# A change to a kernel

A Trainium2 kernel in Tile. Each change is traced through the code before it is run; then its result is given, and at the end why.

## The inputs

From the reference program:

~~~python
D_MODEL = 1024
BATCH = 1
SEQ = 4096
DEPTH = 1
CHUNK = 64
N_MIXERS = 2
N_POOL_LAYERS = (DEPTH + N_MIXERS - 1) // N_MIXERS
N_GLA_LAYERS = DEPTH // N_MIXERS
POOL_WIDTH = D_MODEL
POOL_WINDOWS = (2, 4, 8, 16)
POOL_GROUPS = len(POOL_WINDOWS)
POOL_GROUP_DIM = POOL_WIDTH // POOL_GROUPS
GLA_HEADS = 4
GLA_KEY_WIDTH = D_MODEL // 2
GLA_VALUE_WIDTH = D_MODEL
GLA_HEAD_K = GLA_KEY_WIDTH // GLA_HEADS
GLA_HEAD_V = GLA_VALUE_WIDTH // GLA_HEADS
GLA_GATE_RANK = 16
GLA_GATE_NORMALIZER = 16.0
GLA_IN_WIDTH = 2 * GLA_KEY_WIDTH + 2 * GLA_VALUE_WIDTH + GLA_GATE_RANK
RMS_EPS = 1e-6
kernel_name = "hybrid_pool_gla_streaming_trunk"
_drawn_inputs = setup_inputs
def setup_inputs(seed: int = 0) -> dict:
    key = jax.random.key(seed)
    ks = jax.random.split(key, 16)
    nrm = jax.random.normal
    f32 = jnp.float32
    NP, NG = N_POOL_LAYERS, N_GLA_LAYERS
    return {
        "x": nrm(ks[0], (BATCH, SEQ, D_MODEL), f32),
        "norm_w": 1.0 + 0.02 * nrm(ks[1], (DEPTH, D_MODEL), f32),
        "pool_in_w": nrm(ks[2], (NP, D_MODEL, 2 * POOL_WIDTH), f32) * D_MODEL ** -0.5,
        "pool_group_w": nrm(ks[3], (NP, POOL_GROUPS, POOL_GROUP_DIM, POOL_GROUP_DIM), f32) * POOL_GROUP_DIM ** -0.5,
        "pool_group_b": 0.02 * nrm(ks[4], (NP, POOL_GROUPS, POOL_GROUP_DIM), f32),
        "pool_scale": 1.0 + 0.1 * nrm(ks[5], (NP, POOL_WIDTH), f32),
        "pool_out_w": nrm(ks[6], (NP, POOL_WIDTH, D_MODEL), f32) * POOL_WIDTH ** -0.5,
        "gla_in_w": nrm(ks[7], (NG, D_MODEL, GLA_IN_WIDTH), f32) * D_MODEL ** -0.5,
        "gla_gk_w": nrm(ks[8], (NG, GLA_GATE_RANK, GLA_KEY_WIDTH), f32) * GLA_GATE_RANK ** -0.5,
        "gla_gk_b": 0.02 * nrm(ks[9], (NG, GLA_KEY_WIDTH), f32),
        "gla_head_norm_w": 1.0 + 0.02 * nrm(ks[10], (NG, GLA_HEAD_V), f32),
        "gla_out_w": nrm(ks[11], (NG, GLA_VALUE_WIDTH, D_MODEL), f32) * GLA_VALUE_WIDTH ** -0.5,
        "final_norm_w": 1.0 + 0.02 * nrm(ks[12], (D_MODEL,), f32),
    }
def setup_inputs(seed=0):
    import zlib
    import numpy as np
    out = dict(_drawn_inputs(seed))
    spreads = {}
    factors = {'norm_w': 3.958, 'pool_group_b': 5.392, 'final_norm_w': 2.888}
    for name, (base, spread) in spreads.items():
        noise = np.random.default_rng([zlib.crc32(name.encode()), seed]).standard_normal(out[name].shape)
        drawn = base * np.exp(spread * noise) if base else spread * noise
        out[name] = __import__('jax').numpy.asarray(drawn.astype(out[name].dtype))
    for name, factor in factors.items():
        out[name] = (out[name] * factor).astype(out[name].dtype)
    return out
~~~

## The kernel

This version passes the check below.

~~~python
from collections import deque
from contextlib import ExitStack
import numpy as np
import concourse.bass as bass
import concourse.tile as tile
from concourse import mybir
from concourse._compat import with_exitstack
F32 = mybir.dt.float32
F32R = mybir.dt.float32r
AF = mybir.ActivationFunctionType
ALU = mybir.AluOpType
P = 128
D = 1024
S = 4096
H = 512
TB = 1024
NB = S // TB
NK = D // P
TO = 512
NBO = S // TO
TH = TO // 2
HIST = 16
NS = 11
NV = 8
EPS = 1e-6
P1, P2, P3, P4, P5, P6, P7 = range(1, 8)
ORDER_IN = (P1, P2, P6, P7, P5, P4, P3)
ORDER_OUT = (P1, P7, P6, P2, P5, P4, P3)
class Slots:
    clock = 0
    def __init__(self, tiles):
        self.free = deque((0, t) for t in tiles)
        self.used = {}
    def age(self):
        return self.free[0][0] if self.free else float("inf")
    def take(self, view):
        _, t = self.free.popleft()
        ap = view(t)
        self.used[id(ap)] = (ap, t)
        return ap
    def give(self, ap):
        _, t = self.used.pop(id(ap))
        Slots.clock += 1
        self.free.append((Slots.clock, t))
@with_exitstack
def kernel_body(
    ctx: ExitStack,
    tc: tile.TileContext,
    x: bass.AP,
    xt: bass.AP,
    in_w: bass.AP,
    wut: bass.AP,
    group_w: bass.AP,
    cols: bass.AP,
    inv_count: bass.AP,
    eye: bass.AP,
    out_w: bass.AP,
    final_w: bass.AP,
    out: bass.AP,
):
    nc = tc.nc
    const = ctx.enter_context(tc.tile_pool(name="const", bufs=1))
    mem = ctx.enter_context(tc.tile_pool(name="mem", bufs=1))
    small = ctx.enter_context(tc.tile_pool(name="small", bufs=2))
    psum = ctx.enter_context(tc.tile_pool(name="psum", bufs=1, space=bass.MemoryType.PSUM))
    dram = ctx.enter_context(tc.tile_pool(name="dram", bufs=1, space=bass.MemoryType.DRAM))
    banks = [psum.tile([P, H], F32, tag=f"bank{i}", name=f"bank{i}") for i in range(8)]
    def new_w(i):
        return [
            mem.tile([P, 2, 2, H], F32R, tag=f"w{i}_{h}", name=f"w{i}_{h}") for h in range(2)
        ]
    w = {i: new_w(i) for i in (P1, P2, P6, P7)}
    ops = [mem.tile([P, 4 * H], F32R, tag=f"op{i}", name=f"op{i}") for i in range(4)]
    st = Slots([mem.tile([P, D], F32, tag=f"st{i}", name=f"st{i}") for i in range(NS)])
    vt = Slots(
        [mem.tile([P, 2 * (HIST + H)], F32, tag=f"vt{i}", name=f"vt{i}") for i in range(NV)]
    )
    def unused_w(*products):
        tiles = [
            mem.tile([P, 4 * H], F32, tag=f"w{i}_{h}", name=f"early{i}_{h}")
            for i in products for h in range(2)
        ]
        return Slots([t[:, j * D : (j + 1) * D] for t in tiles for j in range(2)])
    early, early5 = unused_w(P4, P3), unused_w(P5)
    keep = [3]
    def take(pattern="p (a b) -> p a b", pool=None, **sizes):
        sizes = sizes or {"a": 2}
        if pool is None:
            spare = len(vt.free) > keep[0] or not st.free
            pool = vt if spare and vt.age() < st.age() else st
        return pool.take(lambda t: t[:, 0:D].rearrange(pattern, **sizes))
    def take_v():
        return vt.take(lambda t: t.rearrange("p (a b) -> p a b", a=2))
    def give(ap):
        next(p for p in (st, vt, early, early5) if id(ap) in p.used).give(ap)
    def add(dst, a, b):
        nc.vector.tensor_tensor(out=dst, in0=a, in1=b, op=ALU.add)
    def sub(dst, a, b):
        nc.vector.tensor_tensor(out=dst, in0=a, in1=b, op=ALU.subtract)
    def mul(dst, a, b):
        nc.vector.tensor_tensor(out=dst, in0=a, in1=b, op=ALU.mult)
    def copy(dst, src, func=AF.Copy):
        nc.scalar.activation(dst, src, func)
    def split(dst, src):
        copy(dst[:, 0], src)
        sub(dst[:, 1], src, dst[:, 0].bitcast(F32))
    colt = const.tile([P, 24], F32, name="colt")
    norm_c = [colt[:, k : k + 1] for k in range(NK)]
    bias_c = [colt[:, 8 + k : 9 + k] for k in range(NK)]
    scale_c = [colt[:, 16 + k : 17 + k] for k in range(NK)]
    invt = const.tile([P, 4, HIST], F32, name="invt")
    tails = const.tile([P, 2, 2, HIST], F32, name="tails")
    wvd = [dram.tile([P, 2, H], F32, name=f"wvd{k}") for k in range(4)]
    wbd = {
        i: [dram.tile([P, 2, H], F32, name=f"wbd{i}_{h}") for h in range(2)]
        for i in range(P1, P7 + 1)
    }
    wod = {
        i: [dram.tile([P, 2, H], F32, name=f"wod{i}_{h}") for h in range(2)]
        for i in range(P1, P7 + 1)
    }
    sd = [
        {
            i: [dram.tile([P, 2, H], F32, name=f"sd{b}_{i}_{h}") for h in range(2)]
            for i in (P1, P2, P7, P4)
        }
        for b in range(NB)
    ]
    yd = [dram.tile([P, NK, TO], F32, name=f"yd{b}") for b in range(NBO)]
    rd = [[dram.tile([1, H], F32, name=f"rd{b}_{t}") for t in range(2)] for b in range(NB)]
    def rsqrt(dst, tmp, ms):
        nc.scalar.activation(tmp, ms, AF.Sqrt)
        nc.vector.reciprocal(out=dst, in_=tmp)
        mul(tmp, dst, ms)
        mul(tmp, tmp, dst)
        nc.vector.tensor_scalar(
            out=tmp, in0=tmp, scalar1=-0.5, scalar2=1.5, op0=ALU.mult, op1=ALU.add
        )
        mul(dst, dst, tmp)
    def load_rows(mat, k, c):
        u = take()
        nc.sync.dma_start(
            out=u, in_=mat[k * P : (k + 2) * P, c : c + H].rearrange("(t p) c -> p t c", p=P)
        )
        return u
    def copy_scaled(dst, u, c):
        nc.scalar.activation(dst[:, 0], u, AF.Copy, scale=c)
        nc.vector.scalar_tensor_tensor(
            out=dst[:, 1], in0=u, scalar=c, in1=dst[:, 0].bitcast(F32),
            op0=ALU.mult, op1=ALU.subtract,
        )
    def scale_rows(u, cs):
        for j in range(2):
            nc.scalar.activation(u[:, j], u[:, j], AF.Copy, scale=cs[j])
    def split_scaled(dst, u, cs):
        for j in range(2):
            copy_scaled(dst[:, :, j], u[:, j], cs[j])
    def combine(b11, b21, b12, b22):
        sub(b12, b22, b12)
        add(b11, b12, b11)
        sub(b21, b21, b11)
        t1 = take()
        sub(t1, b22, b11)
        return {P6: b11, P7: b12, P5: t1, P4: b21, P3: b22}
    def pair(cs, h, kh):
        k = 4 * kh + 2 * h
        return cs[k : k + 2]
    def store_weights(dst, h, b11, b21, b12, b22):
        nc.sync.dma_start(out=dst[P1][h], in_=b11)
        nc.sync.dma_start(out=dst[P2][h], in_=b21)
        for i, u in combine(b11, b21, b12, b22).items():
            nc.sync.dma_start(out=dst[i][h], in_=u)
            give(u)
    def make_wb(h):
        g0 = load_rows(in_w, 2 * h, D + H)
        g1 = load_rows(in_w, 4 + 2 * h, D + H)
        v0, v1 = take(), take()
        nc.sync.dma_start(out=v0, in_=wvd[h])
        nc.sync.dma_start(out=v1, in_=wvd[2 + h])
        scale_rows(g0, pair(norm_c, h, 0))
        scale_rows(g1, pair(norm_c, h, 1))
        store_weights(wbd, h, g0, g1, v0, v1)
    def make_wo(h):
        us = {}
        for n in range(2):
            for kh in range(2):
                us[kh, n] = load_rows(out_w, 4 * kh + 2 * h, n * H)
                scale_rows(us[kh, n], pair(scale_c, h, kh))
        store_weights(wod, h, us[0, 0], us[1, 0], us[0, 1], us[1, 1])
    def load_w(src, i):
        for h in range(2):
            u = take()
            nc.sync.dma_start(out=u, in_=src[i][h])
            split(w[i][h], u)
            give(u)
    def load_group_w(q):
        g = take("p (t c) -> p t c", early, t=4)
        for j in range(2):
            c = slice(2 * j, 2 * j + 2)
            nc.sync.dma_start(
                out=g[:, c, :], in_=group_w[2 * q + j].rearrange("(t p) c -> p t c", p=P)
            )
        return g
    def load_wut(q, k, pool):
        r = take("p (k t c) -> p k t c", pool, k=2, t=4)
        nc.sync.dma_start(out=r, in_=wut[q, k : k + 2].rearrange("k p t c -> p k t c"))
        return r
    def fold(q, k, g, r, ps2, o):
        for kk in range(2):
            for j in range(2):
                for t in range(2):
                    mm = nc.tensor.matmul(
                        ps2[kk][:, j * 256 : (j + 1) * 256],
                        r[:, kk, 2 * j + t, :],
                        g[:, 2 * j + t, :],
                        start=(t == 0),
                        stop=(t == 1),
                    )
            with tc.high_priority():
                nc.scalar.activation(o[:, kk], ps2[kk], AF.Copy, scale=norm_c[k + kk])
        give(r)
        return mm
    sums, held = {}, {}
    def load_row(b, half, j, pool=None):
        row = b * TB + (1 - half) * H
        rows = x[row : row + H, :].rearrange("(p j) d -> p j d", j=4)
        u = take("p (a b) -> p a b", pool, a=1)
        nc.sync.dma_start(out=u[:, 0], in_=rows[:, j, :])
        held[b, half, j] = u
    def square_row(b, half, j):
        if j == 0:
            sums[b, half] = small.tile([P, 4], F32, tag="ss", name=f"ss{b}_{half}")
        u = held.pop((b, half, j))
        nc.scalar.activation(
            u[:, 0], u[:, 0], AF.Square, accum_out=sums[b, half][:, j : j + 1]
        )
        give(u)
    def stats(b, half):
        ms = small.tile([P, 4], F32, tag="ms", name=f"ms{b}_{half}")
        nc.vector.tensor_scalar(
            out=ms, in0=sums[b, half], scalar1=1.0 / D, scalar2=EPS, op0=ALU.mult, op1=ALU.add
        )
        tmp = small.tile([P, 4], F32, tag="tmp", name=f"tmp{b}_{half}")
        rs = small.tile([P, 4], F32, tag="rs", name=f"rs{b}_{half}")
        rsqrt(rs, tmp, ms)
        return rs
    def store_rs(b, half, rs):
        nc.sync.dma_start(out=rd[b][half][0].rearrange("(p j) -> p j", j=4), in_=rs)
    def spread_rs(half, rs, after):
        hl = small.tile([P, 2, 4], F32R, tag="hl", name=f"hl{half}")
        split(hl, rs)
        r = w[P7][0]
        for s in range(2):
            nc.vector.tensor_tensor(
                out=r[:, s, 0].rearrange("p (a j) -> p a j", j=4),
                in0=ident.rearrange("p a b -> p (a b)")[:, 0:P].unsqueeze(2).to_broadcast([P, P, 4]),
                in1=hl[:, s].bitcast(F32).unsqueeze(1).to_broadcast([P, P, 4]),
                op=ALU.mult,
            )
        with tc.issue_after(after):
            for s in range(2):
                nc.tensor.matmul(
                    banks[7], ones, r[:, s, 0], start=s == 0, stop=s == 1, skip_group_check=True
                )
        if half == 0:
            rstd[0] = take()
        copy(rstd[0][:, half], banks[7])
    rstd = {}
    def load_rstd(b, half):
        if half == 0:
            rstd[b] = take()
        nc.sync.dma_start(out=rstd[b][:, half], in_=rd[b][half][0].partition_broadcast(P))
    def normalize(b, half, u):
        mul(u, u, rstd[b][:, half].unsqueeze(1).to_broadcast([P, 2, H]))
    xs = [{} for _ in range(NB)]
    turn = [0]
    def next_op(pattern, **sizes):
        t = ops[turn[0] % 4]
        turn[0] += 1
        return t.rearrange(pattern, **sizes)
    def split_halves(us, saved=None):
        ts = []
        for h, u in enumerate(us):
            t = next_op("p (s a b) -> p s a b", s=2, a=2)
            split(t, u)
            if saved is not None:
                nc.scalar.dma_start(out=saved[h], in_=u)
            ts.append(t)
        return ts
    def load_x(b, half, kh):
        us = []
        for h in range(2):
            u = take()
            k = 4 * kh + 2 * h
            nc.sync.dma_start(out=u, in_=xt[2 * b + 1 - half, :, k : k + 2, :])
            us.append(u)
        return us
    def load_saved(b, i):
        us = []
        for h in range(2):
            u = take()
            nc.sync.dma_start(out=u, in_=sd[b][i][h])
            us.append(u)
        return us
    def load_in(q, b, i):
        s = xs[b]
        if i == P1:
            s["11"] = load_saved(b, P1) if q else load_x(b, 0, 0)
        elif i == P2:
            s["12"] = load_saved(b, P2) if q else load_x(b, 0, 1)
        elif i == P6:
            s["21"] = load_saved(b, P7) if q else load_x(b, 1, 0)
            s["22"] = load_saved(b, P4) if q else load_x(b, 1, 1)
    def form_in(q, b, i):
        s = xs[b]
        if i in (P1, P2):
            if q == 0 and b > 0:
                for u in s["11" if i == P1 else "12"]:
                    normalize(b, 0, u)
        elif i == P6:
            s["2"] = [take(pool=early if q == 0 and b == 0 else None) for _ in range(2)]
            for h in range(2):
                if q == 0:
                    sub(s["21"][h], s["11"][h], s["21"][h])
                sub(s["2"][h], s["22"][h], s["21"][h])
        elif i == P5:
            for h in range(2):
                add(s["11"][h], s["2"][h], s["11"][h])
            for u in s.pop("2"):
                give(u)
    def normalize_a2(b):
        for h in range(2):
            normalize(b, 1, xs[b]["21"][h])
            normalize(b, 1, xs[b]["22"][h])
        if b > 0:
            give(rstd.pop(b))
    def split_in(q, b, i):
        s = xs[b]
        key = {P1: "11", P2: "12", P6: "2", P7: "21", P5: "11", P4: "22", P3: "12"}[i]
        raw = q == 0 and b == 0
        unsaved = q == 1 or raw and i in (P1, P2)
        t = split_halves(s[key], None if unsaved else sd[b].get(i))
        if i == P6 and not raw:
            form_s4(b)
        if i not in (P1, P2, P6):
            for u in s.pop(key):
                give(u)
        return t
    def form_s4(b):
        for u, s2 in zip(xs[b]["12"], xs[b]["2"]):
            sub(u, u, s2)
    last_mm = [None]
    def mm3(ps, lt, r, start, stop):
        for n, (a, b) in enumerate(((lt[0], r[0]), (lt[0], r[1]), (lt[1], r[0]))):
            last_mm[0] = nc.tensor.matmul(
                ps, a, b, start=start and n == 0, stop=stop and n == 2, skip_group_check=True
            )
    bank_of = {P1: "x", P2: "x", P6: "y", P5: "y", P3: "y", P7: "v", P4: "v"}
    def product_in(i, t, sets, by_bank):
        ps = sets[bank_of[i]]
        halves = [(h, ct) for h in range(2) for ct in range(4)]
        if by_bank:
            halves = [(h, ct) for ct in range(4) for h in range(2)]
        for h, ct in halves:
            c = slice(ct * P, (ct + 1) * P)
            for kk in range(2):
                mm3(
                    ps[ct],
                    (w[i][h][:, 0, kk, c], w[i][h][:, 1, kk, c]),
                    (t[h][:, 0, kk], t[h][:, 1, kk]),
                    i in (P1, P7) and h == 0 and kk == 0,
                    h == 1 and kk == 1,
                )
    def product_out(i, t, sets):
        ps = sets[bank_of[i]]
        for j in range(2):
            c = slice(j * P, (j + 1) * P)
            for k in range(4):
                wk = w[i][k // 2]
                mm3(
                    ps[j],
                    (t[:, 0, k, c], t[:, 1, k, c]),
                    (wk[:, 0, k % 2], wk[:, 1, k % 2]),
                    i in (P1, P7) and k == 0,
                    k == 3,
                )
    def pool(b, q, half, vs, sgs):
        first = b == 0 and half == 1
        last = b == NB - 1 and half == 0
        end = HIST + H
        for g in range(2):
            grp = 2 * q + g
            win = 2 << grp
            v, sg = vs[g], sgs[g]
            if first:
                nc.vector.memset(v[:, :, 0:HIST], 0.0)
                if win == 2:
                    copy(v[:, :, HIST - 1 : HIST], v[:, :, HIST : HIST + 1])
            else:
                copy(v[:, :, 0:HIST], tails[:, g])
            if not last:
                copy(tails[:, g], v[:, :, H:])
            s = take_v()
            at = HIST
            if win == 2:
                sub(s[:, :, at:], v[:, :, at - 1 : end - 1], v[:, :, at:])
            else:
                lo = HIST - (win - 2)
                add(s[:, :, lo:], v[:, :, lo:end], v[:, :, lo - 1 : end - 1])
                n = 2
                while n < win:
                    lo = HIST - (win - 2 * n)
                    size = end - lo
                    a = at - HIST + lo
                    add(s[:, :, a - n : a - n + size], s[:, :, a : a + size],
                        s[:, :, a - n : a - n + size])
                    at -= n
                    n *= 2
                if first:
                    mul(
                        s[:, :, at : at + HIST], s[:, :, at : at + HIST],
                        invt[:, grp].unsqueeze(1).to_broadcast([P, 2, HIST]),
                    )
                nc.vector.scalar_tensor_tensor(
                    out=s[:, :, at : at + H], in0=s[:, :, at : at + H], scalar=1.0 / win,
                    in1=v[:, :, HIST:], op0=ALU.mult, op1=ALU.subtract,
                )
            for j in range(2):
                nc.vector.scalar_tensor_tensor(
                    out=sg[:, j], in0=s[:, j, at : at + H], scalar=bias_c[2 * grp + j],
                    in1=sg[:, j], op0=ALU.add, op1=ALU.mult,
                )
            nc.sync.dma_start(
                out=yd[2 * b + 1 - half][:, 2 * grp : 2 * grp + 2, :], in_=sg
            )
            give(v)
            give(s)
            give(sg)
    ev = {}
    def cells(us, lo=0):
        return [us[c // 2][:, c % 2, lo:] for c in range(4)]
    def evict_in(b, q, i, sets):
        ps = sets[bank_of[i]]
        raw = q == 0 and b == 0
        if i == P1:
            if raw:
                ev["21"] = [take() for _ in range(2)]
                for c, u in enumerate(cells(ev["21"])):
                    copy(u, ps[c])
            else:
                for c in range(4):
                    copy(sets["y"][c], ps[c])
        elif i == P2:
            ev["11"] = [take() for _ in range(2)]
            for c, u in enumerate(cells(ev["11"])):
                if raw:
                    mul(u, ps[c], rstd[b][:, 0])
                else:
                    copy(u, ps[c], AF.Silu)
            if raw:
                for u in ev["11"]:
                    copy(u, u, AF.Silu)
        elif i == P6:
            if not raw:
                ev["21"] = [take() for _ in range(2)]
            for c, u in enumerate(cells(ev["21"])):
                copy(u, ps[c])
        elif i == P7:
            ev["22"] = [take_v() for _ in range(2)]
            for c, u in enumerate(cells(ev["22"], HIST)):
                copy(u, ps[c])
        elif i == P5:
            for c, u in enumerate(cells(ev["22"], HIST)):
                add(u, ps[c], u)
        elif i == P4:
            for c, u in enumerate(cells(ev["21"])):
                add(u, ps[c], u)
            for u in ev["21"]:
                copy(u, u, AF.Silu)
        else:
            ev["12"] = [take_v() for _ in range(2)]
            for c, u in enumerate(cells(ev["12"], HIST)):
                copy(u, ps[c])
    oxs = [{} for _ in range(NBO)]
    hs = [{} for _ in range(NBO)]
    def load_y(b, half, kh):
        u = take("p (a b) -> p a b", a=4)
        t = (1 - half) * TH
        nc.sync.dma_start(out=u, in_=yd[b][:, 4 * kh : 4 * kh + 4, t : t + TH])
        return u
    def load_h(b, half):
        for j in range(2):
            u = take("p (a b) -> p a b", a=2)
            r = b * TO + (1 - half) * TH + j * P
            nc.sync.dma_start(out=u.rearrange("p a b -> p (a b)"), in_=x[r : r + P, :])
            hs[b][half, j] = u
    def load_o(b, i):
        s = oxs[b]
        if i == P1:
            s["11"] = load_y(b, 0, 0)
        elif i == P7:
            s["21"] = load_y(b, 1, 0)
        elif i == P6:
            s["22"] = load_y(b, 1, 1)
        elif i == P2:
            s["12"] = load_y(b, 0, 1)
            load_h(b, 1)
        elif i == P5:
            load_h(b, 0)
    def split_o(b, i):
        s = oxs[b]
        t = next_op("p (s a b) -> p s a b", s=2, a=4)
        if i == P7:
            s["3"] = take("p (a b) -> p a b", a=4)
            sub(s["3"], s["11"], s["21"])
        elif i == P6:
            add(s["21"], s["21"], s["22"])
            sub(s["11"], s["21"], s["11"])
        elif i == P3:
            sub(s["12"], s["12"], s["11"])
            give(s.pop("11"))
        key = {P1: "11", P7: "3", P6: "11", P2: "12", P5: "21", P4: "22", P3: "12"}[i]
        split(t, s[key])
        if i not in (P1, P6, P2):
            give(s.pop(key))
        return t
    fw = []
    def mean_square(b, half, ss, tag=""):
        n = ss.shape[1]
        ms = small.tile([P, n], F32, tag="ms", name=f"oms{b}_{half}{tag}")
        nc.vector.tensor_scalar(
            out=ms, in0=ss, scalar1=1.0 / D, scalar2=EPS, op0=ALU.mult, op1=ALU.add
        )
        return ms
    def inverse(b, half, ms, tag=""):
        n = ms.shape[1]
        tmp = small.tile([P, n], F32, tag="tmp", name=f"otmp{b}_{half}{tag}")
        rs = small.tile([P, n], F32, tag="rs", name=f"ors{b}_{half}{tag}")
        rsqrt(rs, tmp, ms)
        return rs
    def row_of(b, half, j):
        r = b * TO + (1 - half) * TH + j * P
        return slice(r, r + P)
    def finish(b, half):
        ss = small.tile([P, 2], F32, tag="ss", name=f"oss{b}_{half}")
        us = [hs[b].pop((half, j)) for j in range(2)]
        for j in range(2):
            junk = take("p (a b) -> p a b", a=2)
            nc.scalar.activation(junk, us[j], AF.Square, accum_out=ss[:, j : j + 1])
            give(junk)
        rs = inverse(b, half, mean_square(b, half, ss))
        for j in range(2):
            nc.vector.scalar_tensor_tensor(
                out=us[j], in0=us[j], scalar=rs[:, j : j + 1], in1=fw[0],
                op0=ALU.mult, op1=ALU.mult,
            )
            nc.sync.dma_start(
                out=out[row_of(b, half, j), :], in_=us[j].rearrange("p a b -> p (a b)")
            )
            give(us[j])
    left = {}
    def start_last(b):
        ss = small.tile([P, 2], F32, tag="ss", name=f"lss{b}")
        junk = take()
        for j in range(2):
            u = hs[b][0, j][:, 0]
            nc.scalar.activation(junk[:, j], u, AF.Square, accum_out=ss[:, j : j + 1])
            mul(u, u, fw[0][:, 0])
        left["ms"] = mean_square(b, 0, ss, "l")
        left["junk"] = junk
    def finish_last(b, j):
        u, ms, junk = hs[b].pop((0, j)), left["ms"], left["junk"]
        ss = small.tile([P, 1], F32, tag="ss", name=f"rss{b}_{j}")
        nc.scalar.activation(junk[:, j], u[:, 1], AF.Square, accum_out=ss)
        nc.vector.tensor_scalar(
            out=ss, in0=ss, scalar1=1.0 / D, scalar2=ms[:, j : j + 1], op0=ALU.mult, op1=ALU.add
        )
        rs = inverse(b, 0, ss, f"r{j}")
        rows = row_of(b, 0, j)
        nc.scalar.activation(u[:, 0], u[:, 0], AF.Copy, scale=rs)
        nc.sync.dma_start(out=out[rows, :H], in_=u[:, 0])
        nc.vector.scalar_tensor_tensor(
            out=u[:, 1], in0=u[:, 1], scalar=rs, in1=fw[0][:, 1], op0=ALU.mult, op1=ALU.mult
        )
        nc.sync.dma_start(out=out[rows, H:], in_=u[:, 1])
    def evict_o(b, i, sets):
        ps = sets[bank_of[i]]
        final = b == NBO - 1
        for j in range(2):
            if i == P1:
                copy(sets["y"][j], ps[j])
                continue
            half, n = {P7: (1, 1), P6: (1, 0), P2: (0, 0), P5: (1, 1), P4: (1, 0), P3: (0, 1)}[i]
            u = hs[b][half, j][:, n]
            add(u, ps[j], u)
            if i == P3 and final:
                finish_last(b, j)
        if i == P2 and final:
            start_last(b)
        if i == P4:
            finish(b, 1)
        elif i == P3 and not final:
            finish(b, 0)
    steps = [("a", b, i) for b in range(NB) for i in ORDER_IN]
    steps += [("b", b, i) for b in range(NB) for i in ORDER_IN]
    steps += [("o", b, i) for b in range(NBO) for i in ORDER_OUT]
    split_up = {}
    def step(n):
        return steps[n] if n < len(steps) else (None, 0, 0)
    def load(n):
        kind, b, i = step(n)
        if kind == "o":
            load_o(b, i)
        elif kind:
            load_in(kind == "b", b, i)
    def form(n):
        kind, b, i = step(n)
        if kind in ("a", "b"):
            form_in(kind == "b", b, i)
    def split_step(n):
        kind, b, i = step(n)
        if kind == "o":
            split_up[n] = split_o(b, i)
        elif kind:
            split_up[n] = split_in(kind == "b", b, i)
    def sets_of(kind, b):
        if kind == "o":
            r = 3 * b
            p = [banks[2 * ((r + j) % 4) : 2 * ((r + j) % 4) + 2] for j in range(3)]
            return {"x": p[0], "v": p[1], "y": p[2]}
        return {"x": banks[0:4], "v": banks[0:4], "y": banks[4:8]}
    def run(n):
        kind, b, i = steps[n]
        sets = sets_of(kind, b)
        if kind == "o":
            product_out(i, split_up.pop(n), sets)
            evict_o(b, i, sets)
        else:
            product_in(i, split_up.pop(n), sets, i == P1)
            if n == 1:
                return
            evict_in(b, 0 if kind == "a" else 1, i, sets)
    pending = []
    def pool_later(n):
        kind, b, i = steps[n]
        if i == P4:
            args = (b, 0 if kind == "a" else 1, 1, ev.pop("22"), ev.pop("21"))
            wait = 0 if kind == "a" else 1 if b < NB - 1 else 2
        elif i == P3:
            args = (b, 0 if kind == "a" else 1, 0, ev.pop("12"), ev.pop("11"))
            wait = 1 if kind == "a" else 2 if b < NB - 1 else 5
        else:
            return
        pending.append((n + wait, args))
    def pool_due(n):
        while pending and pending[0][0] <= n:
            pool(*pending.pop(0)[1])
    warm = ops[3][:, 0:H]
    nc.vector.memset(warm.bitcast(F32), 0.0)
    for c in range(12):
        nc.tensor.matmul(
            banks[4 + c % 4], warm[:, 0:P], warm, start=True, stop=True, skip_group_check=True
        )
    nc.scalar.dma_start(out=colt, in_=cols)
    xs[0]["11"] = [take() for _ in range(2)]
    g0 = [take() for _ in range(2)]
    first = [next_op("p (s a b) -> p s a b", s=2, a=2) for _ in range(2)]
    for k in range(4):
        h, kk = divmod(k, 2)
        with tc.high_priority():
            nc.sync.dma_start(out=xs[0]["11"][h][:, kk], in_=xt[1, :, k, :])
            nc.scalar.dma_start(out=g0[h][:, kk], in_=in_w[k * P : (k + 1) * P, D : D + H])
    for k in range(4):
        h, kk = divmod(k, 2)
        split(first[h][:, :, kk], xs[0]["11"][h][:, kk])
        copy_scaled(w[P1][h][:, :, kk], g0[h][:, kk], norm_c[k])
        for ct in range(4):
            c = slice(ct * P, (ct + 1) * P)
            wk = w[P1][h]
            mm3(
                banks[ct], (wk[:, 0, kk, c], wk[:, 1, kk, c]),
                (first[h][:, 0, kk], first[h][:, 1, kk]), k == 0, k == 3,
            )
    load(1)
    g1 = [load_rows(in_w, 4 + 2 * h, D) for h in range(2)]
    ident = take(pool=early)
    nc.sync.dma_start(out=ident.rearrange("p a b -> p (a b)")[:, 0:P], in_=eye)
    ones = w[P7][1][:, 0, 0, 0:P]
    nc.vector.memset(ones.bitcast(F32), 1.0)
    with tc.high_priority():
        evict_in(0, 0, P1, sets_of("a", 0))
    split_step(1)
    for h in range(2):
        split_scaled(w[P2][h], g1[h], pair(norm_c, h, 1))
    for j in range(4):
        load_row(0, 0, j)
    chunks = [(h, 2 * h, 4 + 2 * h) for h in range(2)]
    gw = load_group_w(0)
    ru = {(0, 0): [load_wut(0, k, early5) for k in chunks[0][1:]]}
    for j in range(4):
        square_row(0, 0, j)
    rs = stats(0, 0)
    for j in range(4):
        load_row(0, 1, j)
    ru[0, 1] = [load_wut(0, k, early5) for k in chunks[1][1:]]
    run(1)
    spread_rs(0, rs, last_mm[0].ins)
    for j in range(4):
        square_row(0, 1, j)
    rs = stats(0, 1)
    load(2)
    gw1 = load_group_w(1)
    for h in range(2):
        scale_rows(g0[h], pair(norm_c, h, 0))
    evict_in(0, 0, P2, sets_of("a", 0))
    for u in cells(ev["21"]):
        mul(u, u, rstd[0][:, 0])
    for u in xs[0]["11"]:
        normalize(0, 0, u)
    v0, v1 = [None] * 2, [None] * 2
    for h, ka, kb in chunks:
        v0[h], v1[h] = take(pool=early), take()
        mm = fold(0, ka, gw, ru[0, h][0], banks[4:6], v0[h])
        if h == 1:
            spread_rs(1, rs, mm.ins)
            give(ident)
            normalize_a2(0)
        fold(0, kb, gw, ru[0, h][1], banks[6:8], v1[h])
        sub(v0[h], v1[h], v0[h])
        add(g0[h], v0[h], g0[h])
        split(w[P6][h], g0[h])
    give(gw)
    gw = gw1
    form(2)
    for h, *ks in chunks:
        for m, k in enumerate(ks):
            r = load_wut(1, k, early if h == 0 else early5)
            o = take(pool=early5)
            fold(1, k, gw, r, banks[4 + 2 * m : 6 + 2 * m], o)
            nc.sync.dma_start(out=wvd[2 * m + h], in_=o)
            give(o)
    give(gw)
    prime = w[P1][0]
    for c in range(4):
        nc.tensor.matmul(
            banks[4 + c], prime[:, 0, 0, 0:P], prime[:, 0, 0], start=True, stop=True,
            skip_group_check=True,
        )
        copy(banks[4 + c], cells(ev["21"])[c])
    split_step(2)
    for h in range(2):
        split(w[P7][h], v0[h])
        give(v0[h])
    nc.sync.dma_start(out=invt, in_=inv_count)
    nc.scalar.activation(colt[:, 8:10], colt[:, 8:10], AF.Copy, scale=2.0)
    nc.scalar.activation(colt[:, 16:18], colt[:, 16:18], AF.Copy, scale=0.5)
    def rest_of_first(n):
        i = ORDER_IN[n]
        if i == P6:
            for h in range(2):
                normalize(0, 0, xs[0]["12"][h])
                nc.sync.dma_start(out=sd[0][P1][h], in_=xs[0]["11"][h])
                nc.sync.dma_start(out=sd[0][P2][h], in_=xs[0]["12"][h])
            give(rstd.pop(0))
            form_s4(0)
            w[P5] = new_w(P5)
            for h in range(2):
                scale_rows(g1[h], pair(norm_c, h, 1))
                t1 = take(pool=early)
                sub(t1, v1[h], g0[h])
                sub(g1[h], g1[h], g0[h])
                split(w[P5][h], t1)
                give(t1)
                give(g0[h])
        elif i == P7:
            w[P4] = new_w(P4)
            for h in range(2):
                split(w[P4][h], g1[h])
                give(g1[h])
        elif i == P5:
            w[P3] = new_w(P3)
            for h in range(2):
                split(w[P3][h], v1[h])
                give(v1[h])
    at = {"load": 2, "split": 2}
    def advance(what, n, f, reach):
        while at[what] + 1 < len(steps) and at[what] + 1 <= n + reach(*steps[at[what] + 1]):
            at[what] += 1
            f(at[what])
    def load_reach(kind, b, i):
        return 3 if kind == "a" and i == P6 else 4 if kind == "o" else 3
    def split_reach(kind, b, i):
        return 2 if kind == "o" and (b, i) != (0, P1) else 1
    def row_plan(b):
        if b == 0:
            return (
                {P6: range(4), P7: (4, 5), P5: (6, 7)},
                {P7: range(4), P5: (4, 5), P4: (6, 7)},
            )
        return (
            {P1: (0, 1), P2: (2, 3), P6: (4, 5), P7: (6, 7)},
            {P6: (0, 1), P7: (2, 3), P5: (4, 5), P4: (6, 7)},
        )
    scales = {}
    for n in range(2, len(steps)):
        kind, b, i = steps[n]
        ahead = kind == "a" and b + 1 < NB
        keep[0] = 5 if kind == "b" and b == NB - 1 else 3
        advance("load", n, load, load_reach)
        if ahead:
            rows, squares = row_plan(b)
            for half, rs in scales.items():
                store_rs(b + 1, half, rs)
                load_rstd(b + 1, half)
            scales.clear()
            for j in squares.get(i, ()):
                square_row(b + 1, j // 4, j % 4)
                if j % 4 == 3:
                    scales[j // 4] = stats(b + 1, j // 4)
            for j in rows.get(i, ()):
                load_row(b + 1, j // 4, j % 4, early if b == 0 and i == P6 else None)
        if kind == "a" and b == 0:
            rest_of_first(n)
        if kind == "a" and b > 0 and i == P1:
            normalize_a2(b)
        form(n + 2)
        advance("split", n, split_step, split_reach)
        pool_due(n)
        run(n)
        if kind in ("a", "b"):
            pool_later(n)
            if kind == "a":
                pool_due(n)
            if b == NB - 1:
                load_w(wbd if kind == "a" else wod, i)
            if i == P5:
                if kind == "a" and b in (1, 2):
                    make_wb(b - 1)
                elif kind == "b" and b in (1, 2):
                    make_wo(b - 1)
            if kind == "b" and b == NB - 1 and i == P3:
                f = take("p (a b) -> p a b", a=2)
                nc.sync.dma_start(
                    out=f.rearrange("p a b -> p (a b)"), in_=final_w.partition_broadcast(P)
                )
                fw.append(f)
def kernel(**inputs):
    import concourse.bacc as bacc
    from concourse.bass_utils import run_bass_kernel_spmd
    x = np.ascontiguousarray(inputs["x"][0])
    in_w = inputs["pool_in_w"][0]
    group_w = np.ascontiguousarray(inputs["pool_group_w"][0])
    def by_part(v):
        return np.ascontiguousarray(v).reshape(NK, P).T
    wut = in_w[:, :D].T.reshape(2, 4, P, NK, P).transpose(0, 3, 2, 1, 4)
    cols = np.concatenate(
        [
            by_part(inputs["norm_w"][0]),
            by_part(inputs["pool_group_b"][0].reshape(-1)),
            by_part(inputs["pool_scale"][0]),
        ],
        axis=1,
    )
    inv = np.array(
        [[(2 << g) / min(t + 1, 2 << g) for t in range(HIST)] for g in range(4)], np.float32
    )
    given = {
        "x": x,
        "xt": x.reshape(S // H, H, NK, P).transpose(0, 3, 2, 1),
        "in_w": in_w,
        "wut": wut,
        "group_w": group_w,
        "cols": cols,
        "inv_count": np.broadcast_to(inv, (P, 4, HIST)),
        "eye": np.eye(P, dtype=np.float32),
        "out_w": inputs["pool_out_w"][0],
        "final_w": inputs["final_norm_w"],
    }
    nc = bacc.Bacc(
        "TRN2", target_bir_lowering=False, num_devices=1, dynamic_dma_scratch_size=1024
    )
    arrays, args = {}, []
    for name, a in given.items():
        a = np.ascontiguousarray(a)
        arrays[f"in_{name}"] = a
        args.append(
            nc.dram_tensor(f"in_{name}", a.shape, mybir.dt.from_np(a.dtype), kind="ExternalInput").ap()
        )
    args.append(nc.dram_tensor("out_0", (S, D), F32, kind="ExternalOutput").ap())
    with tile.TileContext(nc) as tc:
        kernel_body(tc, *args)
    r = run_bass_kernel_spmd(nc, [arrays], core_ids=[0])
    return r.results[0]["out_0"].reshape(1, S, D)
~~~

## The check

Each version is built for the chip and then run in the instruction-level simulator with its race detector on. The run must end, and the outputs must be finite and agree with the reference within bounds. A version can fail by a data race, a semaphore race, a deadlock, NaN or inf, wrong values, a read of memory that it has not written, or a refusal by the build. The simulator fills memory that was never written with NaN and refuses most reads of bytes that still belong to an earlier tile. Tile gives a tile its slot at its first write; tiles of one tag take their slots in the order in which the code first writes them, while other ready work may be reordered; a deadlock over slots is found when the kernel is built.

## Change 1, to the kernel above

~~~diff
--- before.py
+++ after.py
@@ -81,7 +81,7 @@
             for i in products for h in range(2)
         ]
         return Slots([t[:, j * D : (j + 1) * D] for t in tiles for j in range(2)])
-    early, early5 = unused_w(P4, P3), unused_w(P5)
+    early = unused_w(P4, P3, P5)
     keep = [3]
     def take(pattern="p (a b) -> p a b", pool=None, **sizes):
         sizes = sizes or {"a": 2}
@@ -92,7 +92,7 @@
     def take_v():
         return vt.take(lambda t: t.rearrange("p (a b) -> p a b", a=2))
     def give(ap):
-        next(p for p in (st, vt, early, early5) if id(ap) in p.used).give(ap)
+        next(p for p in (st, vt, early) if id(ap) in p.used).give(ap)
     def add(dst, a, b):
         nc.vector.tensor_tensor(out=dst, in0=a, in1=b, op=ALU.add)
     def sub(dst, a, b):
@@ -201,25 +201,27 @@
                 out=g[:, c, :], in_=group_w[2 * q + j].rearrange("(t p) c -> p t c", p=P)
             )
         return g
-    def load_wut(q, k, pool):
-        r = take("p (k t c) -> p k t c", pool, k=2, t=4)
-        nc.sync.dma_start(out=r, in_=wut[q, k : k + 2].rearrange("k p t c -> p k t c"))
+    def load_wut(q, k, by=2):
+        r = take("p (k t c) -> p k t c", early, k=2, t=4)
+        for kk in range(0, 2, by):
+            nc.sync.dma_start(
+                out=r[:, kk : kk + by],
+                in_=wut[q, k + kk : k + kk + by].rearrange("k p t c -> p k t c"),
+            )
         return r
     def fold(q, k, g, r, ps2, o):
         for kk in range(2):
             for j in range(2):
                 for t in range(2):
-                    mm = nc.tensor.matmul(
+                    nc.tensor.matmul(
                         ps2[kk][:, j * 256 : (j + 1) * 256],
                         r[:, kk, 2 * j + t, :],
                         g[:, 2 * j + t, :],
                         start=(t == 0),
                         stop=(t == 1),
                     )
-            with tc.high_priority():
-                nc.scalar.activation(o[:, kk], ps2[kk], AF.Copy, scale=norm_c[k + kk])
+            nc.scalar.activation(o[:, kk], ps2[kk], AF.Copy, scale=norm_c[k + kk])
         give(r)
-        return mm
     sums, held = {}, {}
     def load_row(b, half, j, pool=None):
         row = b * TB + (1 - half) * H
@@ -246,7 +248,7 @@
         return rs
     def store_rs(b, half, rs):
         nc.sync.dma_start(out=rd[b][half][0].rearrange("(p j) -> p j", j=4), in_=rs)
-    def spread_rs(half, rs, after):
+    def spread_rs(half, rs):
         hl = small.tile([P, 2, 4], F32R, tag="hl", name=f"hl{half}")
         split(hl, rs)
         r = w[P7][0]
@@ -257,11 +259,10 @@
                 in1=hl[:, s].bitcast(F32).unsqueeze(1).to_broadcast([P, P, 4]),
                 op=ALU.mult,
             )
-        with tc.issue_after(after):
-            for s in range(2):
-                nc.tensor.matmul(
-                    banks[7], ones, r[:, s, 0], start=s == 0, stop=s == 1, skip_group_check=True
-                )
+        for s in range(2):
+            nc.tensor.matmul(
+                banks[7], ones, r[:, s, 0], start=s == 0, stop=s == 1, skip_group_check=True
+            )
         if half == 0:
             rstd[0] = take()
         copy(rstd[0][:, half], banks[7])
@@ -314,7 +315,7 @@
     def form_in(q, b, i):
         s = xs[b]
         if i in (P1, P2):
-            if q == 0 and b > 0:
+            if q == 0:
                 for u in s["11" if i == P1 else "12"]:
                     normalize(b, 0, u)
         elif i == P6:
@@ -332,15 +333,12 @@
         for h in range(2):
             normalize(b, 1, xs[b]["21"][h])
             normalize(b, 1, xs[b]["22"][h])
-        if b > 0:
-            give(rstd.pop(b))
+        give(rstd.pop(b))
     def split_in(q, b, i):
         s = xs[b]
         key = {P1: "11", P2: "12", P6: "2", P7: "21", P5: "11", P4: "22", P3: "12"}[i]
-        raw = q == 0 and b == 0
-        unsaved = q == 1 or raw and i in (P1, P2)
-        t = split_halves(s[key], None if unsaved else sd[b].get(i))
-        if i == P6 and not raw:
+        t = split_halves(s[key], None if q else sd[b].get(i))
+        if i == P6:
             form_s4(b)
         if i not in (P1, P2, P6):
             for u in s.pop(key):
@@ -349,19 +347,20 @@
     def form_s4(b):
         for u, s2 in zip(xs[b]["12"], xs[b]["2"]):
             sub(u, u, s2)
-    last_mm = [None]
     def mm3(ps, lt, r, start, stop):
         for n, (a, b) in enumerate(((lt[0], r[0]), (lt[0], r[1]), (lt[1], r[0]))):
-            last_mm[0] = nc.tensor.matmul(
+            nc.tensor.matmul(
                 ps, a, b, start=start and n == 0, stop=stop and n == 2, skip_group_check=True
             )
     bank_of = {P1: "x", P2: "x", P6: "y", P5: "y", P3: "y", P7: "v", P4: "v"}
-    def product_in(i, t, sets, by_bank):
+    def product_in(i, t, sets, by_bank, between=None):
         ps = sets[bank_of[i]]
         halves = [(h, ct) for h in range(2) for ct in range(4)]
         if by_bank:
             halves = [(h, ct) for ct in range(4) for h in range(2)]
-        for h, ct in halves:
+        for n, (h, ct) in enumerate(halves):
+            if n == 4 and between:
+                between()
             c = slice(ct * P, (ct + 1) * P)
             for kk in range(2):
                 mm3(
@@ -441,28 +440,15 @@
         return [us[c // 2][:, c % 2, lo:] for c in range(4)]
     def evict_in(b, q, i, sets):
         ps = sets[bank_of[i]]
-        raw = q == 0 and b == 0
         if i == P1:
-            if raw:
-                ev["21"] = [take() for _ in range(2)]
-                for c, u in enumerate(cells(ev["21"])):
-                    copy(u, ps[c])
-            else:
-                for c in range(4):
-                    copy(sets["y"][c], ps[c])
+            for c in range(4):
+                copy(sets["y"][c], ps[c])
         elif i == P2:
             ev["11"] = [take() for _ in range(2)]
             for c, u in enumerate(cells(ev["11"])):
-                if raw:
-                    mul(u, ps[c], rstd[b][:, 0])
-                else:
-                    copy(u, ps[c], AF.Silu)
-            if raw:
-                for u in ev["11"]:
-                    copy(u, u, AF.Silu)
+                copy(u, ps[c], AF.Silu)
         elif i == P6:
-            if not raw:
-                ev["21"] = [take() for _ in range(2)]
+            ev["21"] = [take() for _ in range(2)]
             for c, u in enumerate(cells(ev["21"])):
                 copy(u, ps[c])
         elif i == P7:
@@ -629,16 +615,14 @@
             p = [banks[2 * ((r + j) % 4) : 2 * ((r + j) % 4) + 2] for j in range(3)]
             return {"x": p[0], "v": p[1], "y": p[2]}
         return {"x": banks[0:4], "v": banks[0:4], "y": banks[4:8]}
-    def run(n):
+    def run(n, between=None):
         kind, b, i = steps[n]
         sets = sets_of(kind, b)
         if kind == "o":
             product_out(i, split_up.pop(n), sets)
             evict_o(b, i, sets)
         else:
-            product_in(i, split_up.pop(n), sets, i == P1)
-            if n == 1:
-                return
+            product_in(i, split_up.pop(n), sets, i == P1, between)
             evict_in(b, 0 if kind == "a" else 1, i, sets)
     pending = []
     def pool_later(n):
@@ -657,96 +641,85 @@
             pool(*pending.pop(0)[1])
     warm = ops[3][:, 0:H]
     nc.vector.memset(warm.bitcast(F32), 0.0)
-    for c in range(12):
+    for c in range(14):
         nc.tensor.matmul(
             banks[4 + c % 4], warm[:, 0:P], warm, start=True, stop=True, skip_group_check=True
         )
     nc.scalar.dma_start(out=colt, in_=cols)
-    xs[0]["11"] = [take() for _ in range(2)]
-    g0 = [take() for _ in range(2)]
-    first = [next_op("p (s a b) -> p s a b", s=2, a=2) for _ in range(2)]
-    for k in range(4):
-        h, kk = divmod(k, 2)
-        with tc.high_priority():
-            nc.sync.dma_start(out=xs[0]["11"][h][:, kk], in_=xt[1, :, k, :])
-            nc.scalar.dma_start(out=g0[h][:, kk], in_=in_w[k * P : (k + 1) * P, D : D + H])
-    for k in range(4):
-        h, kk = divmod(k, 2)
-        split(first[h][:, :, kk], xs[0]["11"][h][:, kk])
-        copy_scaled(w[P1][h][:, :, kk], g0[h][:, kk], norm_c[k])
-        for ct in range(4):
-            c = slice(ct * P, (ct + 1) * P)
-            wk = w[P1][h]
-            mm3(
-                banks[ct], (wk[:, 0, kk, c], wk[:, 1, kk, c]),
-                (first[h][:, 0, kk], first[h][:, 1, kk]), k == 0, k == 3,
-            )
+    ones = w[P7][1][:, 0, 0, 0:P]
+    nc.vector.memset(ones.bitcast(F32), 1.0)
+    chunks = [(h, k) for h in range(2) for k in (2 * h, 4 + 2 * h)]
+    gw, ru, g0 = [None] * 2, {}, []
+    gw[0] = load_group_w(0)
+    ru[0, 0] = load_wut(0, 0, by=1)
+    ru[0, 4] = load_wut(0, 4)
+    g0.append(load_rows(in_w, 0, D))
+    ru[0, 2] = load_wut(0, 2)
+    g0.append(load_rows(in_w, 2, D))
+    load_row(0, 0, 0)
+    load_row(0, 0, 1)
+    ru[0, 6] = load_wut(0, 6)
+    load_row(0, 0, 2)
+    load_row(0, 0, 3)
+    ident = take(pool=early)
+    nc.sync.dma_start(out=ident.rearrange("p a b -> p (a b)")[:, 0:P], in_=eye)
+    gw[1] = load_group_w(1)
+    ru[1, 0] = load_wut(1, 0)
+    load(0)
+    v0, v1 = [None] * 2, [None] * 2
+    for n, (h, k) in enumerate(chunks):
+        if k < 4:
+            o = v0[h] = take()
+        else:
+            o = v1[h] = take(pool=early)
+        fold(0, k, gw[0], ru[0, k], banks[2 * (n % 2) : 2 * (n % 2) + 2], o)
+        if n == 1:
+            for hh in range(2):
+                split_scaled(w[P1][hh], g0[hh], pair(norm_c, hh, 0))
+        elif n == 2:
+            for j in range(4):
+                square_row(0, 0, j)
+            rs = stats(0, 0)
+    give(gw[0])
+    for h, k in chunks[1:]:
+        ru[1, k] = load_wut(1, k)
+    for j in range(4):
+        load_row(0, 1, j, early if j < 2 else None)
     load(1)
     g1 = [load_rows(in_w, 4 + 2 * h, D) for h in range(2)]
-    ident = take(pool=early)
-    nc.sync.dma_start(out=ident.rearrange("p a b -> p (a b)")[:, 0:P], in_=eye)
-    ones = w[P7][1][:, 0, 0, 0:P]
-    nc.vector.memset(ones.bitcast(F32), 1.0)
-    with tc.high_priority():
-        evict_in(0, 0, P1, sets_of("a", 0))
+    def second_side(h):
+        sub(v0[h], v1[h], v0[h])
+        for j, c in enumerate(pair(norm_c, h, 0)):
+            nc.vector.scalar_tensor_tensor(
+                out=g0[h][:, j], in0=g0[h][:, j], scalar=c, in1=v0[h][:, j],
+                op0=ALU.mult, op1=ALU.add,
+            )
+        split(w[P6][h], g0[h])
+    for n, (h, k) in enumerate(chunks):
+        o = take(pool=early)
+        fold(1, k, gw[1], ru[1, k], banks[2 * (n % 2) : 2 * (n % 2) + 2], o)
+        nc.sync.dma_start(out=wvd[k // 2], in_=o)
+        give(o)
+        if n == 0:
+            spread_rs(0, rs)
+            form(0)
+            split_step(0)
+            second_side(0)
+    give(gw[1])
+    load(2)
+    for j in range(4):
+        square_row(0, 1, j)
+    rs = stats(0, 1)
+    run(0, lambda: spread_rs(1, rs))
+    give(ident)
+    form(1)
     split_step(1)
     for h in range(2):
         split_scaled(w[P2][h], g1[h], pair(norm_c, h, 1))
-    for j in range(4):
-        load_row(0, 0, j)
-    chunks = [(h, 2 * h, 4 + 2 * h) for h in range(2)]
-    gw = load_group_w(0)
-    ru = {(0, 0): [load_wut(0, k, early5) for k in chunks[0][1:]]}
-    for j in range(4):
-        square_row(0, 0, j)
-    rs = stats(0, 0)
-    for j in range(4):
-        load_row(0, 1, j)
-    ru[0, 1] = [load_wut(0, k, early5) for k in chunks[1][1:]]
+    second_side(1)
+    normalize_a2(0)
+    form(2)
     run(1)
-    spread_rs(0, rs, last_mm[0].ins)
-    for j in range(4):
-        square_row(0, 1, j)
-    rs = stats(0, 1)
-    load(2)
-    gw1 = load_group_w(1)
-    for h in range(2):
-        scale_rows(g0[h], pair(norm_c, h, 0))
-    evict_in(0, 0, P2, sets_of("a", 0))
-    for u in cells(ev["21"]):
-        mul(u, u, rstd[0][:, 0])
-    for u in xs[0]["11"]:
-        normalize(0, 0, u)
-    v0, v1 = [None] * 2, [None] * 2
-    for h, ka, kb in chunks:
-        v0[h], v1[h] = take(pool=early), take()
-        mm = fold(0, ka, gw, ru[0, h][0], banks[4:6], v0[h])
-        if h == 1:
-            spread_rs(1, rs, mm.ins)
-            give(ident)
-            normalize_a2(0)
-        fold(0, kb, gw, ru[0, h][1], banks[6:8], v1[h])
-        sub(v0[h], v1[h], v0[h])
-        add(g0[h], v0[h], g0[h])
-        split(w[P6][h], g0[h])
-    give(gw)
-    gw = gw1
-    form(2)
-    for h, *ks in chunks:
-        for m, k in enumerate(ks):
-            r = load_wut(1, k, early if h == 0 else early5)
-            o = take(pool=early5)
-            fold(1, k, gw, r, banks[4 + 2 * m : 6 + 2 * m], o)
-            nc.sync.dma_start(out=wvd[2 * m + h], in_=o)
-            give(o)
-    give(gw)
-    prime = w[P1][0]
-    for c in range(4):
-        nc.tensor.matmul(
-            banks[4 + c], prime[:, 0, 0, 0:P], prime[:, 0, 0], start=True, stop=True,
-            skip_group_check=True,
-        )
-        copy(banks[4 + c], cells(ev["21"])[c])
     split_step(2)
     for h in range(2):
         split(w[P7][h], v0[h])
@@ -757,20 +730,17 @@
     def rest_of_first(n):
         i = ORDER_IN[n]
         if i == P6:
-            for h in range(2):
-                normalize(0, 0, xs[0]["12"][h])
-                nc.sync.dma_start(out=sd[0][P1][h], in_=xs[0]["11"][h])
-                nc.sync.dma_start(out=sd[0][P2][h], in_=xs[0]["12"][h])
-            give(rstd.pop(0))
-            form_s4(0)
             w[P5] = new_w(P5)
             for h in range(2):
-                scale_rows(g1[h], pair(norm_c, h, 1))
                 t1 = take(pool=early)
                 sub(t1, v1[h], g0[h])
-                sub(g1[h], g1[h], g0[h])
                 split(w[P5][h], t1)
                 give(t1)
+                for j, c in enumerate(pair(norm_c, h, 1)):
+                    nc.vector.scalar_tensor_tensor(
+                        out=g1[h][:, j], in0=g1[h][:, j], scalar=c, in1=g0[h][:, j],
+                        op0=ALU.mult, op1=ALU.subtract,
+                    )
                 give(g0[h])
         elif i == P7:
             w[P4] = new_w(P4)
~~~

### Trace

1. The diff in order.
- `early5` is gone: `early = unused_w(P4, P3, P5)`, 12 half-tile views on tags w4_h, w3_h, w5_h.
- `give` searches `st, vt, early`.
- `load_wut` always takes from `early` and has optional per-kk DMAs.
- `fold` loses its priority and return value; `spread_rs` loses `issue_after` (bank 7, w7 tiles).
- `form_in`, `normalize_a2`, `split_in` and `evict_in` lose their block-0 special cases (rstd, sd, ev).
- `product_in` and `run` gain `between`.
- The prologue is rewritten: 14 warm matmuls, folds on banks 0-3, v0 from `take()`, v1 from `early`, `second_side`, ordinary runs of steps 0 and 1.
- `rest_of_first(P6)` makes w5 and takes t1 from `early`; g1 is scaled and subtracted in one instruction.

2. General slots: can `popleft` meet an empty deque? There are 11 st and 8 vt, 19 in all, and vt can be drawn once st is empty. Takes: g0 2, rows 4, load(0) 2, v0 2 make 10. Four rows go back at n == 2, leaving 6. Then rows 2, load(1) 2, g1 2, rstd 1, load(2) 4 make 17. Two rows go back (15), `normalize_a2` returns rstd (14), P2 eviction takes 2 (16), and v0 goes back (14). The prologue's peak of 17 is below 19, so the Python allocation holds there.

3. Do the names exist before use? `form(0)` calls `normalize(0, 0, u)`, which reads `rstd[0][:, 0]`; `spread_rs(0, rs)` writes it just before. `spread_rs(1, rs)` runs inside `run(0)`, and `normalize_a2(0)` follows. `sums` is made by `square_row` at j == 0. `ones` is set by memset before any spread. This closes.

4. Are the DRAM indices right? `wvd[k // 2]` for k = 0, 4, 2, 6 gives 0, 2, 1, 3. `make_wb(h)` reads `wvd[h]` and `wvd[2 + h]`, that is k = 2h and k = 4 + 2h. They match.

5. Does the spread in the middle of P1 damage a bank? P1 accumulates in banks 0-3; the spread writes bank 7. P1's eviction copies into banks 4-7 after that in code order, and `copy(rstd[0][:, half], banks[7])` precedes it. Tile tracks the dependencies on that tensor. The PSUM page of the Trainium skill says a `first_mm` matmul clears only the bank containing its output, so P1's open sums survive. This closes.

6. The operands of the new `scalar_tensor_tensor` are SBUF tiles with a [P, 1] fp32 scalar, all [P, H]. In `second_side`, g0·c + v0 matches the old scale and add. In `rest_of_first`, g1·c − g0 matches the old scale and subtract. The values are right.

7. The merged early pool: which physical views do the long-lived values occupy? The deque is FIFO. Name the views 4_0a, 4_0b, 4_1a, 4_1b, 3_0a, 3_0b, 3_1a, 3_1b, 5_0a, 5_0b, 5_1a, 5_1b.
- gw[0] = 4_0a; ru[0,0] = 4_0b; ru[0,4] = 4_1a; ru[0,2] = 4_1b; ru[0,6] = 3_0a; ident = 3_0b; gw[1] = 3_1a; ru[1,0] = 3_1b. Free: 5_0a, 5_0b, 5_1a, 5_1b.
- First fold trip, k = 0: v0[0] is general; 4_0b is given to the tail.
- Second, k = 4: `o = v1[h] = take(pool=early)` gives v1[0] = 5_0a; 4_1a is returned.
- Third, k = 2: general; 4_1b is returned.
- Last, k = 6: v1[1] = 5_0b; 3_0a is returned.
So both v1 halves sit in the early tile of tag w5_0.

8. Continuing. `give(gw[0])` appends 4_0a. Free: 5_1a, 5_1b, 4_0b, 4_1a, 4_1b, 3_0a, 4_0a.
- ru[1,4] = 5_1a; ru[1,2] = 5_1b; ru[1,6] = 4_0b; the two early rows take 4_1a and 4_1b. Free: 3_0a, 4_0a.
- Second fold loop: o = 3_0a, return 3_1b then 3_0a; o = 4_0a, return 5_1a then 4_0a; o = 3_1b, return 5_1b then 3_1b; o = 3_0a, return 4_0b then 3_0a. Free: 5_1a, 4_0a, 5_1b, 3_1b, 4_0b, 3_0a.
- gw[1] returns 3_1a; the rows return 4_1a and 4_1b; ident returns 3_0b.
- `form(2)` takes s["2"] = 5_1a, 4_0a. Free: 5_1b, 3_1b, 4_0b, 3_0a, 3_1a, 4_1a, 4_1b, 3_0b.

9. Trip n = 2 (P6). `row_plan(0)` gives `P6: range(4)`, so four `load_row` calls take 5_1b, 3_1b, 4_0b, 3_0a before `rest_of_first`. Then `t1 = take(pool=early)`: for h = 0 it is 3_1a, for h = 1 it is 4_1a (3_1a goes to the tail).

10. Can `split(w[P5][0], t1)` get its slot? The tag w5_0 has one slot (`bufs=1`), held by the early tile until every accessor of that tile has run. Its accessors include v1[0] and v1[1]. They are read at P6 by `sub(t1, v1[h], g0[h])`, and later, at P5, by `split(w[P3][h], v1[h])`. So the first write of w[P5][0] must follow both w[P3] splits.

11. Could the scheduler simply move the w[P3] splits ahead? They carry different tags, so that has to be tested. `split(w[P3][1], v1[1])` first-writes tag w3_1, whose slot is held by the early tile with views 3_1a and 3_1b. 3_1a is the t1 of h = 0, and its readers are the two instructions of `split(w[P5][0], t1)`. The write of w[P3][1] must therefore follow the split into w[P5][0].

12. The circle: w[P5][0] write → release of early 5_0 → read of v1[1] by the w[P3][1] split → slot w3_1 → release of early 3_1 → read of t1 by the w[P5][0] split. Reordering cannot open it, because each link is a slot or a data dependency. A give() in the Python list changes nothing here, since the tile's release covers all its views.

13. Would it differ before the diff? There v1 came from `take()` and w5's early views came from the separate `early5`, whose users had all finished before w5's first write. t1 came from tags w4 and w3, and v1 lay outside all three tags. The circle is new.

14. The remaining tags briefly: s["2"] in 5_1a and 4_0a is given back at `form_in` P5, called from `form(n + 2)` at n = 2 after `rest_of_first`. Its last accessor is the `add` into s["11"], which needs neither w[P5] nor w[P4]. That adds waiting but no second circle by itself.

15. Weighing: indices, operands, bank use and list allocation close. The slot circle between w5_0 and w3_1 is certain on every schedule, because it follows from the fixed FIFO of views. It is met at build time, before any run. The forecast is a deadlock over slots reported by the build.

Verdict before the run: it deadlocks (chance of passing: 3 in 100).

### Result

The version deadlocked.

~~~text
DeadlockException: Deadlock detected!
Tile w3_1_710 (needed by I-713, InstActivation from kernel.py::103) is waiting for a slot of tag 'w3_1' (without tag= or offset=, a tile's tag is its name) of pool 'mem' (bufs=1); all of that tag's slots are held by early3_1_111.
Tile w5_0_549 (needed by I-552, InstActivation from kernel.py::103) is waiting for a slot of tag 'w5_0' (without tag= or offset=, a tile's tag is its name) of pool 'mem' (bufs=1); all of that tag's slots are held by early5_0_112.
If the tiles on a line above must be live at the same time, raise bufs= for their tag or give some of them another tag.
  line 860, in kernel: with tile.TileContext(nc) as tc:
~~~

## Trying a fix

Steps 10 to 12 found it: I-552 wants w5_0, held by early5_0_112 with both v1 halves, and I-713 wants w3_1, held by early3_1_111 with the first t1. The set-off is `o = v1[h] = take(pool=early)`; v0, dead before w5 is written, can take those views instead.

~~~diff
--- before.py
+++ after.py
@@ -670,7 +670,7 @@
     for n, (h, k) in enumerate(chunks):
         if k < 4:
-            o = v0[h] = take()
+            o = v0[h] = take(pool=early)
         else:
-            o = v1[h] = take(pool=early)
+            o = v1[h] = take()
         fold(0, k, gw[0], ru[0, k], banks[2 * (n % 2) : 2 * (n % 2) + 2], o)
         if n == 1:
~~~

The views 5_0a and 5_0b now hold v0, whose last reader is the split into w7, so w5_0 frees without any w3 write. Tag w5_1 still waits for a row's square and the P5 add, neither of which reads w5, w4 or w3. Through block 0 the general peak stays at 17 of 19, and a recount leaves two or more vt tiles for each P7 and P3 eviction there. A race or stall hidden by the deadlock is the remaining risk. Chance of passing: 85 in 100.

The patched version passed the check.

The pass confirms that with `v0` in `early` and `v1` in the general slots the build finds an order, and no second fault shows; the patched version was not run on a chip. The patch cures the fault and keeps the merged pool. It gives up two general slots: `v1` holds them until P5, where `v0` would have left before trip n = 2. The other printed link is the take of `t1`; moving that instead is untried.

## Why change 1 failed

The rule that decides the case comes from the code and the message: `mem` has bufs=1, so the next tile of a tag waits for every accessor of the earlier tile, through all of its views, whatever `give` did in the Python list. The first write of a weight must therefore not wait for a read that itself waits for that weight. Before the change `v1` came from plain `take()`, in tiles that share no tag with a weight, so the splits that read it held no weight's slot.

On a chip. The build stops while the instructions are being ordered, so no program exists and nothing reaches a chip.

The trace in hindsight. The forecast was right. Steps 10 to 12 decided it, resting on the FIFO replay of steps 7 to 9. Recounted, that replay holds: `v1` in 5_0a and 5_0b, the four early rows in 5_1b, 3_1b, 4_0b, 3_0a, then `t1` in 3_1a and 4_1a. Step 2's peak of 17 against 19 slots also holds for the prologue. The failing run left untested what steps 4 to 6 say of indices, banks and operands, since the build ended first. The patched version leaves those lines as they were, and its pass bears them out for the check. The claim that the circle holds on every schedule follows from the code's links; other schedules of the failing version were not run.

To carry over. When scratch views are carved from tiles that share single-slot tags with later weights, replay the FIFO and list, for each new weight's slot, the last reader of every view in the old tile. A value needed for a later weight must not sit in a slot that an earlier weight takes if that earlier weight's source sits in the later one's slot.
